# A change to a kernel

A Trainium2 kernel in raw Bass. Each change is traced through the code before it is run; then its result is given, and at the end why.

## The inputs

From the reference program:

~~~python
D_MODEL = 1024
BATCH = 1
SEQ = 1024
DEPTH = 1
SSD_HEADS = 8
SSD_HEAD_DIM = 64
SSD_INNER = SSD_HEADS * SSD_HEAD_DIM
SSD_GROUPS = 2
SSD_STATE = 128
SSD_CONV = 4
SSD_CHUNK = 128
SSD_XBC = SSD_INNER + 2 * SSD_GROUPS * SSD_STATE
DT_MIN = 0.001
DT_MAX = 0.1
MLA_HEADS = 8
MLA_NOPE = 64
MLA_ROPE = 32
MLA_QK = MLA_NOPE + MLA_ROPE
MLA_V = 64
MLA_Q_RANK = 256
MLA_KV_RANK = 128
MLA_INNER = MLA_HEADS * MLA_V
ROPE_THETA = 10000.0
ATTN_BLOCK = 128
MAX_POS_OFFSET = 4096
D_MIX = SSD_INNER + MLA_INNER
IN_SPLITS = (SSD_INNER, SSD_XBC, SSD_HEADS, MLA_Q_RANK, MLA_KV_RANK, MLA_ROPE)
D_IN_PROJ = sum(IN_SPLITS)
MOE_GROUPS = 4
MOE_EXPERTS_PER_GROUP = 8
MOE_EXPERTS = MOE_GROUPS * MOE_EXPERTS_PER_GROUP
MOE_TOP_K = 2
MOE_FF = 256
N_MOD = 6
EPS = 1e-6
kernel_name = "hymba_ssd_mla_hmoe_block"
~~~

The reference program's inputs, by name, type and shape:

~~~text
x: float32 [1, 1024, 1024]
c: float32 [1, 1024]
positions: int32 [1, 1024]
ada_w: float32 [1, 1024, 6144]
ada_b: float32 [1, 6144]
pre_norm_mix: float32 [1, 1024]
post_norm_mix: float32 [1, 1024]
pre_norm_ffn: float32 [1, 1024]
post_norm_ffn: float32 [1, 1024]
w_in: float32 [1, 1024, 1960]
conv_w: float32 [1, 4, 1024]
conv_b: float32 [1, 1024]
dt_bias: float32 [1, 8]
a_log: float32 [1, 8]
d_skip: float32 [1, 8]
ssd_norm: float32 [1, 512]
q_norm: float32 [1, 256]
w_uq: float32 [1, 256, 8, 96]
kv_norm: float32 [1, 128]
w_ukv: float32 [1, 128, 8, 128]
mla_out_norm: float32 [1, 512]
w_out: float32 [1, 1024, 1024]
w_group_router: float32 [1, 1024, 4]
b_group_router: float32 [1, 4]
w_expert_router: float32 [1, 1024, 32]
b_expert_router: float32 [1, 4, 8]
w_gate: float32 [1, 32, 1024, 256]
w_up: float32 [1, 32, 1024, 256]
w_down: float32 [1, 32, 256, 1024]
~~~

## The kernel

This version passes the check below. Parts that the changes do not touch are left out, as marked.

~~~python
import math
from contextlib import ExitStack
import numpy as np
import concourse.bass as bass
from concourse import mybir
F32 = mybir.dt.float32
BF16 = mybir.dt.bfloat16
I32 = mybir.dt.int32
ALU = mybir.AluOpType
ACT = mybir.ActivationFunctionType
AX_X = mybir.AxisListType.X
P = 128
# ... lines 13 to 18 left out
def hybrid_block(nc, x, c, positions, ada_w, ada_b, pre_norm_mix, post_norm_mix, pre_norm_ffn,
# ... lines 20 to 23 left out
    NT = T // P
    KC = D // P
    H = dt_bias.shape[1]
    TAPS, CH = conv_w.shape[1:]
    NCT = CH // P
    IN_SSD = ssd_norm.shape[1]
    HD = IN_SSD // H
    NX = IN_SSD // P
    G = (CH - IN_SSD) // (2 * P)
# ... lines 33 to 40 left out
    REST = H + RQ + RKV + ROPE
# ... lines 42 to 50 left out
    with ctx:
# ... lines 52 to 61 left out
        tri = keep("tri", [P, P])
# ... lines 63 to 88 left out
        dt_raw = keep("dt_raw", [P, NT, H])
        assert at[0] - FRONT >= 4 * D
        dtb = keep("dtb", [P, H])
        a_row = keep("a_row", [P, H])
        dsk = keep("dsk", [P, H])
# ... lines 94 to 115 left out
        def place(name, off, shape, dt=F32):
            return nc.alloc_sbuf_tensor_at(name, shape, dt, offset=REGION + off)
        W_IN_B = KC * w_in.shape[2] * 4
        R_A = 0
# ... lines 120 to 122 left out
        R_U = R_Z + NT * IN_SSD * 4
        LAT = REST - H
        R_S = R_U + NT * LAT * 4
        R_END = R_S + 24576
        w_x = place("w_x", R_A, [P, KC, CH])
        w_z = place("w_z", R_A + KC * CH * 4, [P, KC, IN_SSD])
        w_rest = place("w_rest", R_A + KC * (CH + IN_SSD) * 4, [P, KC, REST])
        hT = place("hT", R_HT, [P, KC, T])
        xbc = place("xbc", R_X, [P, NCT, T + PAD])
        zs = place("zs", R_Z, [P, NT, IN_SSD])
        u2 = place("u2", R_U, [P, NT, LAT])
        x_in = [place(f"x_in{i}", R_Z + 4096 * i if i < 7 else R_S + 16384, [P, D]) for i in range(NT)]
        acc = place("acc", R_S, [P, 2 * D])
        NQ = 4
        KQ = KC // NQ
        mod_rows4 = [place(f"mod_rows4{q}", R_S + 512 * q, [P, P]) for q in range(NQ)]
        first_rows = place("first_rows", R_S + 2048, [3 * KC, P])
        FIRST_OFF = [R_X + 8192 * i for i in range(4)] + [R_A + KC * CH * 4 + 8192 * i for i in range(3)] + [R_S + 8192]
        ada_first = [place(f"ada_first{i}", o, [P, KC // 2, 2, D // NQ]) for i, o in enumerate(FIRST_OFF)]
        ada_later = [place(f"ada_later{i}", R_S + 8192 * (i + 1), [P, 2 * D]) for i in range(2)]
        conv_tmp = [place(f"conv_tmp{i}", R_S + 16384 + 4096 * i, [P, T]) for i in range(2)]
        junk = place("junk", R_END, [P, D])
        ada_row = place("ada_row", R_U, [1, 2 * D])
        uq_nope = place("uq_nope", R_S + 8192, [P, QC, MH, NOPE])
        uq_pe = place("uq_pe", R_S + 12288, [P, QC, MH, ROPE])
        uk_nope = place("uk_nope", R_S, [P, MH, NOPE])
        uv_w = place("uv_w", R_S + 2048, [P, MH, V])
        RKC = QC + 1
        qT = [place(f"qT{h}", R_A + 4096 * h, [P, T]) for h in range(MH)]
        kT = [place(f"kT{h}", R_A + 32768 + 4096 * h, [P, T]) for h in range(MH)]
        y_mla = place("y_mla", R_A + 65536, [P, NT, INNER])
        cT = place("cT", R_HT + 4 * T, [P, RKC, T])
        k_rep = place("k_rep", R_S + 4096, [P, NT, P // ROPE, ROPE])
        v_sb = [place(f"v_sb{t}", (R_A + 81920 + 2048 * t) if t < 6 else (R_END + 2048 * (t - 6)), [P, MH, V]) for t in range(NT)]
        c_n = place("c_n", R_HT + 4 * T * (RKC + 1), [P, RKC, T])
        k_pe = place("k_pe", R_S + 19456, [P, NT, ROPE])
        rope_t = [place(f"rope_t{i}", R_S + 20480 + 512 * i, [P, MH, HR]) for i in range(4)]
        q_pe = [place(f"q_pe{i}", R_S + 22528 + 1024 * i, [P, MH * ROPE]) for i in range(2)]
        probs = [place(f"probs{i}", R_S + 4096 * i, [P, T]) for i in range(2)]
        probsT = [place(f"probsT{i}", R_S + 8192 + 4096 * i, [P, T]) for i in range(4)]
        o_sb = [place(f"o_sb{i}", R_U + 2048 * i, [P, HALF]) for i in range(2)]
        NH = NT * H
        w_out_sb = place("w_out_sb", R_A, [P, KC, D])
        wide2 = lambda name, off, n=2: [place(f"{name}{i}", off + 2048 * i, [P, IN_SSD]) for i in range(n)]
# ... lines 167 to 173 stand in the diff
        b_tok = [place(f"b_tok{i}", R_A + 61440 + 1024 * i, [P, G * P]) for i in range(2)]
        cb = [place(f"cb{i}", R_A + 63488 + 1024 * i, [P, G, P]) for i in range(2)]
        SLIM = R_U + 8192
        slim = [place(f"slim{i}", SLIM + 256 * i, [P, NT, H]) for i in range(14)]
        dt_x, dt_abs, dt_e, dt_s, dt_z, dt_r, dt_m, dt_all, adt, acs, tot, dec_in, dec_out, dec_all = slim
        big = lambda name, off: place(name, off, [P, D])
        h2_T = place("h2_T", R_A + 81920, [P, KC, P])
        cat = big("cat", R_A + 86016)
        cat_T = [place(f"cat_T{i}", o, [P, KC, P]) for i, o in enumerate((R_A + 90112, R_S))]
        h2 = [big(f"h2_{i}", R_U + 4096 * i) for i in range(2)]
        x2 = [big(f"x2_{i}", R_S + 4096 * (i + 1)) for i in range(2)]
        y_sc = big("y_sc", R_S + 12288)
# ... lines 186 to 191 stand in the diff
        LANE = HT
        front = lambda name, off, shape: nc.alloc_sbuf_tensor_at(name, shape, F32, offset=FRONT + off)
        logits = front("logits", 0, [P, NT, NG + E])
        both = front("both", 1152, [P, NT, E])
        before = front("before", 2176, [P, NT, E])
        lm, cand = (front(f"lm{i}", 3200 + 128 * i, [P, E]) for i in range(2))
        g_max = front("top0", 3584, [P, NT])
        code = front("code", 3680, [P, 1])
        g_code, g_mask = (front(f"g_code{i}", 3712 + 32 * i, [P, NG]) for i in range(2))
        rev = front("rev", 3776, [P, E])
        rank, high, lane = (front(f"rank{i}", 3904 + 64 * i, [P, 2, NT]) for i in range(3))
        g_ex = front("g_ex", 4096, [P, NT, NG])
        g_sum, e2, den = (front(f"den{i}", 4224 + 32 * i, [P, NT]) for i in range(3))
        top8 = front("top8", 4320, [P, NT, 8])
        at8 = nc.alloc_sbuf_tensor_at("at8", [P, 8], mybir.dt.uint32, offset=FRONT + 4576)
        R_RT = R_A + 161792
        R_XG = R_RT + 16384
        lane_oh = place("lane_oh", R_S + 16384, [P, 2, NT, LANE])
        lane_v = place("lane_v", R_A + 24576, [P, 2, NT - 1, LANE])
        lane_last = place("lane_last", R_A + 86016, [P, 2, LANE])
        h2_diag = place("h2_diag", R_A + 86016 + 2 * LANE * 4, [P, P])
        picked = place("picked", R_S + 20480, [P, 2, NT, E])
        prod = place("prod", R_S + 22528, [P, 2, NT, E])
        half_oh = place("half_oh", R_S + 12288, [P, 2, NT, 2 * NTILE])
        late = lambda name, i, shape: place(name, R_S + 4096 + 128 * i, shape)
        n_half, base_t, near32, incl, upto, off_row, off_hit = (late(f"late{i}", i, [P, E])[:, :] for i in range(7))
        he_f, off_f = (late(f"he{i}", 7 + i, [P, 1])[:, :] for i in range(2))
        base_j, half_j = (late(f"base_j{i}", 9 + i, [P, 2, NT]) for i in range(2))
        put_f = place("put_f", R_S + 4096 + 128 * 11, [P, NTILE])
        put_i = put_f.bitcast(I32)
        SLOT_PARTS = ((0, 0, NT), (1, 0, NT // 2), (1, NT // 2, NT))
        assert 4 * T <= 2 ** 23 and T & (T - 1) == 0
        HID_BANK = (4, 7)
        assert FF == FC * P and FC == len(HID_BANK)
        W_OFF = [R_A + 32768, R_A + 57344, R_A + 112640, R_A + 88064, R_A, R_A + 137216]
        assert len(W_OFF) == RING and all(o % 32 == 0 for o in W_OFF) and E * 4 == 128
        UNIT = 8
        SLOT = (2 * KC + 4 * FC) * FF // UNIT
        ring = place("ring", R_A, [P, (R_END + 4096) // (4 * UNIT), UNIT])
# ... lines 231 to 233 left out
        x_g = [place(f"x_g{i}", R_XG + 4096 * i, [P, D]) for i in range(2)]
        xg_T = [nc.alloc_sbuf_tensor_at(f"xg_T{i}", [P, KC, P], F32, offset=SPENT + 4096 * i) for i in range(2)]
        y_e = [place(f"y_e{i}", R_A + 24576 + 4096 * i, [P, D]) for i in range(2)]
        near_gu = place("near_gu", R_RT, [P, 2, KC * FF])
        near_dn = [nc.alloc_sbuf_tensor_at(f"near_dn{i}", [P, D], F32, offset=o) for i, o in enumerate((SPENT + 8192, FRONT))]
        hid_s = [place(f"hid_s{i}", R_A + 81920 + 1024 * i, [P, FF]) for i in range(2)]
        hid = [place(f"hid{i}", R_A + 83968 + 1024 * i, [P, FC, P]) for i in range(2)]
        hid_T = [place(f"hid_T{i}", R_A + 86016 + 1024 * i, [P, FC, P]) for i in range(2)]
        YG_OFF = [R_A + 8192 * i for i in range(NT)]
        YS_OFF = [R_A + 65536 + 4096 * i for i in range(4)] + [R_S + 4096 * i for i in range(4)]
        y_g = [place(f"y_g{i}", o, [P, 2, D]) for i, o in enumerate(YG_OFF)]
        y_sum = [place(f"y_sum{i}", o, [P, D]) for i, o in enumerate(YS_OFF)]
        PE_TILES = (1, 2, 3, 5, 6, 7)
        x2_all = place("x2_all", R_A + 88064, [P, NT, D])
        w_diag = place("w_diag", R_A + 120832, [P, 2 * len(PE_TILES), P])
        PS = ctx.enter_context(nc.psum_tensor("PS", [P, 8, HALF], F32))
        BANK = [PS[:, i, :] for i in range(8)]
        def on_pe(t):
            return sum(1 for v in PE_TILES if v < t)
        def pe_sum(t):
            n = PE_TILES.index(t) % 4 * 2
            return PS[:, n:n + 2, :].rearrange("p a n -> p (a n)")
        NAMES = """c_loaded small_loaded masks_made x_loaded0 x_loaded1 x_loaded2 x_loaded3 x_loaded4 x_loaded5 x_loaded6 x_loaded7
            win_x_loaded0 win_x_loaded1 win_x_loaded2 win_x_loaded3 win_rest_loaded ada_loaded0 ada_loaded1 hs_dve win_hi_loaded
            first_loaded0 first_loaded1 first_loaded2 first_loaded3 first_loaded4 first_loaded5 first_loaded6 first_loaded7
            first_copied first_turned first_small ada_row_loaded rows_loaded c_ready ada_step acc_ready mod1_ready mod_rows_ready
            mod_summed sq_done rstd_done xn_done xT_done hT_act hT_dve unit_done unit_act unit_dve z_done z_read
            rest_done rest_read conv_done conv_silu consts_T consts_read angle_done trig_done c_sq_done
            w_up_loaded kpe_step kpe_spread cn_done cT_done cT_read rope_step kn_done kn_act kn_dve qn_done qn_act qn_dve
            kpeT_done kpe_act kpe_dve kpe_copied pad_zeroed qpe_done qpeT_done qpe_act qpe_dve v_done v_read
            qk_done max_done exp_done pT_done pT_dve pT_act pv_done inv_done o_copied oT_done o_read dt_pos dt_exp a_exp adt_done cums_done cums_read cums_exp ssd_xT ssd_cb ssd_rows
            ssd_diag ssd_off ssd_state ssd_cbm ssd_arg ssd_xd ssd_xsk ssd_m ssd_y1 ssd_prev ssd_b ssd_exp
            ssd_xds ssd_prevd ssd_y ssd_offr fold_pool fold_pe fold_dve w_out_loaded ssd_ysum y_sq_done cat_done catT_done catT_act catT_dve yo_done
            yo_sq y_out x_res_loaded0 x_res_loaded1 x2_done x2_sq h2_half h2_done h2_stored0 h2_stored1 h2T_done
            h2T_act h2T_dve lg_done lg_read w_r_loaded rt_both w_loaded0 w_loaded1 w_loaded2 w_loaded3 w_loaded4 w_loaded5 pool_step dve_step""".split()
        S = {n: sem(n) for n in NAMES}
        LATE = """tx_done tx_act tx_dve gu_done silu_done hid_done th_done th_read dn_done ye_act ye_dve ye_stored0
# ... lines 271 to 277 stand in the diff
            hT_dve unit_done unit_act unit_dve z_done z_read rest_done rest_read conv_done conv_silu consts_T
            consts_read kpe_step kpe_spread cn_done cT_done cT_read rope_step kn_done kn_act kn_dve qn_done qn_act qn_dve
            kpeT_done kpe_act kpe_dve kpe_copied pad_zeroed qpe_done qpeT_done qpe_act qpe_dve v_done v_read w_up_loaded trig_done c_sq_done angle_done
            x_loaded2 x_loaded3 x_loaded4 x_loaded5 x_loaded6 x_loaded7 win_x_loaded1 win_x_loaded2 win_x_loaded3 qk_done max_done exp_done
            pT_done pT_dve pT_act pv_done oT_done""".split()
        S.update({new: S[old] for new, old in zip(LATE, EARLY, strict=False)})
        assert len(LATE) <= len(EARLY)
        block_in = nc.Block()
        block = block_in.__enter__()
        ROW0 = 2 * D
        PARTS = ada_w.shape[2] // ROW0
        ada_v = ada_w[0].rearrange("(p k) n -> p k n", k=KC)
        first_v = ada_w[0][:, 0:ROW0].rearrange("(p k) (s q f) -> p k s q f", k=KC, s=2, q=NQ)
        win_v = w_in[0].rearrange("(k p) n -> p k n", p=P)
        XC0, XC1 = IN_SSD, IN_SSD + CH
        col = lambda v: v[0].rearrange("(p k) -> p k", k=v.shape[1] // P)
        rows = lambda v, n=P: v.partition_broadcast(n)
        def ada_place(n):
            return ada_later[n % 2], n % 2, (n - KC) // 2 + 1
        SMALL = 12
        FIRST = HALF // P
        B1 = modc
        PAIRS = MH // 2
        UNITS = PAIRS * NT * 2
        QUAD = NT // 2
        GROUPS = UNITS // (2 * QUAD)
        QPE = MH * ROPE
        def unit(g):
            return g // (2 * NT), NT - 1 - g % (2 * NT) // 2, g % 2
        def wide_units(n):
            return sum(1 for g in range(n) if unit(g)[1] >= QUAD)
        def pe_rows(h):
            return slice(NOPE, QK) if h % 2 == 0 else slice(ROPE, NOPE)
        def nope_rows(h):
            return slice(h % 2 * NOPE, (h % 2 + 1) * NOPE)
        def depth(h):
            return QK if h % 2 == 0 else P
# ... lines 315 to 376 left out
        def _(pool):
            def link(ins):
                pool_steps[0] += 1
                ins.then_inc(S["pool_step"], 1)
                pool.wait_ge(S["pool_step"], pool_steps[0])
# ... lines 382 to 392 left out
            pool.affine_select(out=tri[:, :], in_=ones[:, :], pattern=[[1, P]], compare_op=ALU.is_ge,
# ... lines 394 to 404 left out
            for t_, v_ in ((G1, post_norm_mix), (A2, pre_norm_ffn), (G2, post_norm_ffn)):
                pool.dma_start(t_[:, :], rows(v_[0])).then_inc(S["rows_loaded"], 16)
# ... lines 407 to 422 left out
            link(pool.tensor_tensor(f(dt_x), dt_raw[:, :, :], dtb[:, :].unsqueeze(1).to_broadcast([P, NT, H]), ALU.add))
# ... lines 424 to 440 left out
            link(pool.tensor_tensor(f(adt), f(dt_all), a_row[:, :].unsqueeze(1).to_broadcast([P, NT, H]), ALU.mult))
# ... lines 442 to 459 left out
        def _(act):
# ... lines 461 to 496 left out
            act.dma_start(dtb[:, :], rows(dt_bias[0])).then_inc(S["small_loaded"], 16)
            act.dma_start(a_row[:, :], rows(a_log[0])).then_inc(S["small_loaded"], 16)
            act.dma_start(dsk[:, :], rows(d_skip[0])).then_inc(S["small_loaded"], 16)
            act.dma_start(qn_col[:, :], col(q_norm)).then_inc(S["small_loaded"], 16)
            act.dma_start(kvn_col[:, :], col(kv_norm)).then_inc(S["small_loaded"], 16)
            act.dma_start(rb_row[:, 0:NG], rows(b_group_router[0])).then_inc(S["small_loaded"], 16)
            act.dma_start(rb_row[:, NG:], rows(b_expert_router[0].rearrange("g e -> (g e)"))).then_inc(S["small_loaded"], 16)
# ... lines 504 to 523 left out
            for t in range(NT):
# ... lines 525 to 527 left out
                act.activation(zs[:, t, :], BANK[t % 2][:, 0:IN_SSD], ACT.Silu).then_inc(S["z_read"], 1)
# ... lines 529 to 591 left out
        def _(dve):
# ... lines 593 to 597 left out
            def link(ins):
                dve.wait_ge(S["dve_step"], mark(ins))
# ... lines 600 to 686 left out
            def mod_rows(part):
                dve.wait_ge(S["rows_loaded"], 48)
                first, second = ((G1, B2), (A2, G2))[part - 1]
                for q in range(4):
# ... lines 691 to 695 left out
                    elif part == 2 and q < 2:
# ... lines 697 to 739 left out
            for t in range(NT):
                dve.wait_ge(S["rest_done"], t + 1)
                dve.tensor_copy(dt_raw[:, t, :], BANK[6 + t % 2][:, 0:H])
                dve.tensor_copy(u2[:, t, :], BANK[6 + t % 2][:, H:REST]).then_inc(S["rest_read"], 1)
# ... lines 744 to 826 left out
        def _(pe):
# ... lines 828 to 876 left out
            def unit_part(n, k0, k1):
# ... lines 878 to 880 left out
                elif n == 4:
# ... lines 882 to 889 left out
            for q in range(NQ):
                for n in range(4):
                    unit_part(n, q * KQ, (q + 1) * KQ)
                    if q < NQ - 1:
# ... lines 894 to 896 left out
                        elif n == 2:
                            first_turn(q + 1)
                    elif n < 2:
# ... lines 900 to 916 left out
            def latent_T(t):
# ... lines 918 to 920 left out
                elif t >= 2:
# ... lines 922 to 926 left out
            for t in range(NT):
                if t >= 2:
                    pe.wait_ge(S["z_read"], t - 1)
                elif t == 0:
                    pe.wait_ge(S["consts_read"], 1)
                for k in range(KC):
                    last = pe.matmul(BANK[t % 2][:, 0:IN_SSD], hT[:, k, t * P:(t + 1) * P], w_z[:, k, :],
# ... lines 934 to 937 left out
                elif t == 0:
# ... lines 939 to 1065 left out
        HG = H // G
# ... lines 1067 to 1076 left out
        def load_gate_up(eng, e, r):
            load_gate(eng, e, r)
            load_up(eng, e, r)
        def load_expert(eng, e, r):
            load_gate_up(eng, e, r)
            load_down(eng, e, r)
        EB = NG
        ROUND = float(2 ** 23)
        FAR = 1.5 * ROUND
        STEPS = 23
        def gather(pool, n):
            pool.indirect_dma_start(x_g[n % 2][:, :], None, h2_rows,
                                    bass.IndirectOffsetOnAxis(ap=idx_i[:, n:n + 1], axis=0),
                                    bounds_check=T - 1, oob_is_err=False).then_inc(S[f"xg_loaded{n % 2}"], 16)
        def steps(eng, run):
            eng.wait_ge(S["pairs_made"], 1)
            n_steps = eng.snap(eng.value_load(free_i[0:1, E - 1:E], min_val=1, max_val=NTILE))
            run(0, STEPS)
            with eng.If(n_steps > STEPS):
                run(STEPS, NTILE)
        def slot_of(eng, m):
            a = eng.value_load(pair_i[m:m + 1, 0:1], min_val=0, max_val=max(W_OFF) // (4 * UNIT))
            return ring[:, bass.ds(a, SLOT), :].rearrange("p a b -> p (a b)")
        def tile(t):
            return 0 <= t < NT
        def out_bank(t):
            return 0 if t == NT - 1 else 6
        with nc.Block() as block:
            @block.sync
            def _(sp):
                def load_x(t):
                    if t >= 2:
                        sp.wait_ge(S["h2_half"], t - 1)
                        sp.wait_ge(S["h2T_done"], t - 1)
                        sp.wait_ge(S[f"x2_stored{t % 2}"], 16 * (t // 2))
                    sp.dma_start(x2[t % 2][:, :], x[0, t * P:(t + 1) * P, :]).then_inc(S[f"x_res_loaded{t % 2}"], 16)
# ... lines 1113 to 1121 stand in the diff
                        sp.wait_ge(S["cat_done"], NT)
                        load_down(sp, 1, 1)
                    sp.wait_ge(S["h2_done"], t + 1)
                    sp.dma_start(h2_rows[t * P:(t + 1) * P, :], h2[t % 2][:, :]).then_inc(S[f"h2_stored{t % 2}"], 16)
                    if t + 2 < NT:
                        load_x(t + 2)
                    if t == NT - 4:
                        sp.wait_ge(S["ssd_off"], NT - 1)
                        sp.wait_ge(S["ssd_m"], 2 * NT)
                        sp.wait_ge(S["cat_done"], 5)
                        load_expert(sp, 2, 2)
                        load_up(sp, 3, 3)
                        load_down(sp, 3, 3)
                        load_gate_up(sp, 1, 1)
                    if t == NT - 2:
                        sp.wait_ge(S["catT_done"], NT)
                        sp.wait_ge(S["yo_done"], NT - 1)
                        load_gate(sp, 3, 3)
                        sp.wait_ge(S["yo_done"], NT)
                        load_expert(sp, 4, 4)
                sp.wait_ge(S["h2_stored0"], 16 * NT // 2)
                load_gate(sp, 5, 5)
                sp.wait_ge(S["lg_done"], NT)
                load_down(sp, 5, 5)
                def landed(e):
                    for part in "wud":
                        sp.wait_ge(S[f"{part}_loaded{e % RING}"], 16 * (e // RING + 1))
                        sp.sem_inc(S[f"{part}_ready"], 1)
                def last_step(e):
                    return sp.value_load(free_i[0:1, e:e + 1], min_val=1, max_val=NTILE)
                for e in range(RING - 2):
                    landed(e)
                sp.wait_ge(S["h2_stored1"], 16 * NT // 2)
                sp.wait_ge(S["xg_loaded0"], 16)
                sp.wait_ge(S["xg_loaded1"], 16)
                load_up(sp, 5, 5)
# ... lines 1158 to 1195 left out
            def _(pool):
# ... lines 1197 to 1200 left out
                def decayed(ch):
# ... lines 1202 to 1204 left out
                    pool.tensor_tensor(heads(xds[ch % 2][:, :]), heads(xd[ch % 2][:, :]), by_head(dec_out[:, ch, :], HD),
                                       ALU.mult).then_inc(S["ssd_xds"], 1)
# ... lines 1207 to 1225 left out
                        inverse_root(pool, 3, t + 2, S["y_sq_done"], 2 * (t + 3), 2, "rstd_y")
                    if tile(t):
                        inverse_root(pool, 6, t, S["x2_sq"], t + 1, 1, "rstd_x2")
                    if 0 < t + 3 < NT - 1:
                        carried(t + 3)
                for u in range(2):
                    pool.wait_ge(S[f"h2_stored{u}"], 16 * NT // 2)
                pool.wait_ge(S["idx_read"], 1)
                gather(pool, 0)
                gather(pool, 1)
                def scatter(n):
                    b = n % 2
                    if n == 0:
                        pool.wait_ge(S["dst_read"], 1)
                    pool.wait_ge(S["ye_act"], n + 1)
                    pool.wait_ge(S["ye_dve"], n + 1)
                    pool.indirect_dma_start(y_rows, bass.IndirectOffsetOnAxis(ap=dst_i[:, n:n + 1], axis=0),
                                            y_e[b][:, :], None,
                                            bounds_check=2 * T - 1, oob_is_err=False).then_inc(S[f"ye_stored{b}"], 16)
                def run(lo, hi):
                    for n in range(lo, hi):
                        if n >= 2:
                            pool.wait_ge(S["tx_done"], n - 1)
                            gather(pool, n)
                        if n >= lo + 3:
                            scatter(n - 3)
                    for n in range(hi - 3, hi):
                        scatter(n)
                    for b in range(2):
                        pool.wait_ge(S[f"ye_stored{b}"], 16 * len(range(b, hi, 2)))
                steps(pool, run)
                for t in range(NT):
                    inverse_root(pool, 7, t, S["ysum_sq"], t + 1)
            @block.tensor
            def _(pe):
                adt_f = adt[:, :, :].rearrange("p t h -> p (t h)")
# ... lines 1262 to 1267 stand in the diff
                    for _ in range(n):
                        pe.matmul(BANK[bank][:, 0:P], ident[:, :], ones[:, :], start=True, stop=True)
# ... lines 1270 to 1275 stand in the diff
                        h = g * HG + j
                        last = pe.matmul(BANK[2][:, j * P:(j + 1) * P], adt[:, ch, h:h + 1].to_broadcast([P, P]),
                                         tri[:, :], start=True, stop=True)
                    last.then_inc(S["ssd_rows"], 1)
                def turned(ch):
                    if ch:
                        pe.wait_ge(S["ssd_prev"], ch)
                    for j in range(NX):
                        last = pe.transpose(BANK[0][:, j * P:(j + 1) * P], chan(j, ch), ident[:, :])
                    last.then_inc(S["ssd_xT"], 1)
                    if ch:
                        pe.wait_ge(S["ssd_b"], ch)
                        pe.wait_ge(S["ssd_cbm"], ch)
                    for g in range(G):
                        pe.transpose(BANK[1][:, g * P:(g + 1) * P], chan(NX + g, ch), ident[:, :])
                    for g in range(G):
                        last = pe.matmul(BANK[1][:, (G + g) * P:(G + g + 1) * P], chan(NX + g, ch), chan(NX + G + g, ch),
                                         start=True, stop=True)
                    last.then_inc(S["ssd_cb"], 1)
                def states(ch):
                    if ch:
                        pe.wait_ge(S["ssd_prev"], ch)
                        pe.wait_ge(S["ssd_y1"], ch)
                        for g in range(G):
                            last = pe.matmul(BANK[3][:, g * GC:(g + 1) * GC], chan(NX + G + g, ch),
                                             state[:, g * GC:(g + 1) * GC], start=True, stop=True)
                        last.then_inc(S["ssd_off"], 1)
                    if ch < NT - 1:
                        pe.wait_ge(S["ssd_b"], ch + 1)
                        pe.wait_ge(S["ssd_xsk"], ch + 1)
                        pe.wait_ge(S["ssd_xds"], ch + 1)
                        for g in range(G):
                            last = pe.matmul(BANK[0][:, g * GC:(g + 1) * GC], b_tok[ch % 2][:, g * P:(g + 1) * P],
                                             xds[ch % 2][:, g * GC:(g + 1) * GC], start=True, stop=True)
                        last.then_inc(S["ssd_state"], 1)
                def diagonal(ch):
                    pe.wait_ge(S["ssd_xd"], ch + 1)
                    if ch:
                        pe.wait_ge(S["ssd_offr"], ch)
                    for h in range(H):
                        if h % HG == 0:
                            pe.wait_ge(S["ssd_m"], 2 * ch + h // HG + 1)
                        last = pe.matmul(BANK[3][:, h * HD:(h + 1) * HD],
                                         decay[ch % 2 * 2 + h // HG][:, h % HG * P:(h % HG + 1) * P],
                                         xd[ch % 2][:, h * HD:(h + 1) * HD], start=True, stop=True)
                    last.then_inc(S["ssd_diag"], 1)
                def cat_T_of(t):
# ... lines 1323 to 1328 stand in the diff
                    if t >= 3:
                        pe.wait_ge(S["lg_read"], t - 2)
                    for k in range(KC):
                        last = pe.transpose(BANK[4 + k // 4][:, k % 4 * P:(k % 4 + 1) * P], cat[:, k::KC], ident[:, :])
                    last.then_inc(S["catT_done"], 1)
                def project(t, m0, m1):
                    for m in range(m0, m1):
                        j, k = m // KC, m % KC
                        if m == 0:
                            pe.wait_ge(S["catT_act"], t + 1)
                            pe.wait_ge(S["catT_dve"], t + 1)
                            if t == NT - 1:
                                pe.wait_ge(S["ssd_xsk"], NT)
                                pe.wait_ge(S["ssd_b"], NT)
                                pe.wait_ge(S["ssd_cbm"], NT)
                            elif t:
                                pe.wait_ge(S["y_out"], t)
                            else:
                                pe.wait_ge(S["cums_read"], 2)
                        last = pe.matmul(BANK[out_bank(t) + j], cat_T[t % 2][:, k, :],
                                         w_out_sb[:, k, j * HALF:(j + 1) * HALF], start=(k == 0), stop=(k == KC - 1))
                        if m == 2 * KC - 1:
                            last.then_inc(S["yo_done"], 1)
                def h2_T_of(t):
                    pe.wait_ge(S["x2_done"], t + 1)
                    pe.wait_ge(S["catT_act"], min(t + 3, NT))
                    pe.wait_ge(S["catT_dve"], min(t + 3, NT))
                    if t:
                        pe.wait_ge(S["lg_read"], t)
                    for k in range(KC):
                        last = pe.transpose(BANK[4 + k // 4][:, k % 4 * P:(k % 4 + 1) * P], x2[t % 2][:, k::KC], ident[:, :])
                        if k == KC // 2 - 1:
                            last.then_inc(S["x2T_half"], 1)
                    last.then_inc(S["h2T_done"], 1)
                def route(t):
                    pe.wait_ge(S["h2T_dve"], t + 1)
# ... lines 1365 to 1369 left out
                for t in range(-3, NT):
# ... lines 1371 to 1391 left out
                    if t == -3:
                        pe.wait_ge(S["cums_read"], 2)
# ... lines 1394 to 1422 left out
                pe.wait_ge(S["h2_scaled"], 1)
                for j in range(D // HALF):
                    last = pe.matmul(BANK[6 + j], h2_diag[:, :], y_sc[:, j * HALF:(j + 1) * HALF], start=False, stop=True)
                last.then_inc(S["h2_sum"], 1)
# ... lines 1427 to 1430 left out
                pe.matmul(BANK[2][:, 0:E], ones[:, :], both[:, NT - 1, :], start=False, stop=True).then_inc(S["counts_done"], 1)
                pe.matmul(BANK[3][:, 0:E], tri_lt[:, :], both[:, NT - 1, :], start=False, stop=True).then_inc(S["ranks_done"], 1)
                busy(5, 14)
                pe.wait_ge(S["h2_done"], NT)
                for i, (j, t0, t1) in enumerate(SLOT_PARTS):
                    pe.wait_ge(S["slots_done"], i + 1)
                    pe.wait_ge(S["lanes_scaled"], j + 1)
# ... lines 1438 to 1440 left out
                last.then_inc(S["idx_done"], 1)
# ... lines 1442 to 1525 left out
            def _(act):
                act.wait_ge(S["cums_read"], 3)
# ... lines 1528 to 1535 left out
                def exp_of(ch, g):
                    act.wait_ge(S["ssd_arg"], 2 * ch + g + 1)
                    d = decay[ch % 2 * 2 + g][:, :]
                    act.activation(d, d, ACT.Exp).then_inc(S["ssd_exp"], 1)
                def y_squares(t):
                    if t >= 2:
                        act.wait_ge(S["yo_sq"], t - 1)
                    elif t:
# ... lines 1544 to 1548 left out
                    act.activation(junk[:, 0:IN_SSD], zs[:, t, :], ACT.Square, scale=IN_SSD ** -0.5,
# ... lines 1550 to 1596 left out
                for j in range(2):
                    act.wait_ge(S["lanes_made"], j + 1)
                    for t in range(NT - 1):
                        last = act.activation(lane_v[:, j, t, :], lane_oh[:, j, t, :], ACT.Copy, scale=v_tab[:, j, t:t + 1])
                    last.then_inc(S["lanes_scaled"], 1)
                    if j == 0:
                        act.wait_ge(S["h2_sum"], 1)
                        act.wait_ge(S["h2_stored1"], 16 * (NT // 2 - 1))
                        act.activation(h2[1][:, :], PS[:, 6:8, :].rearrange("p a n -> p (a n)"), ACT.Copy).then_inc(S["h2_done"], 1)
                act.wait_ge(S["route_act"], 1)
                act.activation(g_ex[:, :, :], g_ex[:, :, :], ACT.Exp).then_inc(S["router_exp"], 1)
                act.wait_ge(S["route_act"], 2)
                act.activation(e2[:, :], e2[:, :], ACT.Exp).then_inc(S["router_exp"], 1)
# ... lines 1610 to 1631 left out
                def nearer(n, w, need):
# ... lines 1633 to 1638 left out
                    act.wait_ge(S["u_ready"], need)
                    act.sem_inc(S["u_here"], 1)
                def nearer_down(n, w, need):
                    act.wait_ge(S["d_ready"], need)
                    act.sem_inc(S["d_here"], 1)
# ... lines 1644 to 1653 left out
                    for n in range(lo, hi):
                        if n + 1 < hi:
                            src = source(n + 1)
                        silu(n)
                        if n + 1 < hi:
                            tx(n + 1)
                            nearer(n + 1, *src)
                        y_of(n)
                        if n + 1 < hi:
                            nearer_down(n + 1, *src)
                steps(act, run)
                def scaled(t):
                    act.wait_ge(S[f"yg_loaded{t}"], 16)
                    act.activation(y_sum[t][:, :], y_g[t][:, 0, :], ACT.Copy, scale=wts[:, 0, t:t + 1])\
                        .then_inc(S["ya_scaled"], 1)
                scaled(0)
                for t in range(NT):
                    if t + 1 < NT and t + 1 not in PE_TILES:
                        scaled(t + 1)
                    if t in PE_TILES:
                        act.wait_ge(S["ysum_pe"], PE_TILES.index(t) + 1)
                    else:
                        act.wait_ge(S["ysum_done"], t + 1 - on_pe(t))
                    if t:
                        act.wait_ge(S["ysum_sq"], t)
                    act.activation(junk[:, :], pe_sum(t) if t in PE_TILES else y_sum[t][:, :], ACT.Square, scale=D ** -0.5,
                                   accum_out=stat[:, 7, t:t + 1]).then_inc(S["ysum_sq"], 1)
            @block.vector
            def _(dve):
                def link(ins):
                    step_dve[0] += 1
                    ins.then_inc(S["dve_step"], 1)
                    dve.wait_ge(S["dve_step"], step_dve[0])
                dve.wait_ge(S["cums_done"], 1)
                flat = lambda t: t[:, :, :].rearrange("p t h -> p (t h)")
                heads = lambda v: v.rearrange("p (h d) -> p h d", d=HD)
                dve.tensor_copy(flat(acs), BANK[6][:, 0:NH]).then_inc(S["cums_read"], 1)
# ... lines 1691 to 1696 stand in the diff
                    dve.wait_ge(S["ssd_xT"], ch + 1)
                    if ch >= 2:
                        dve.wait_ge(S["ssd_diag"], ch - 1)
                        dve.wait_ge(S["ssd_xds"], ch - 1)
                    dve.tensor_tensor(heads(xd[ch % 2][:, :]), heads(BANK[0]), by_head(dt_all[:, ch, :], HD), ALU.mult)\
                        .then_inc(S["ssd_xd"], 1)
                def xsk_of(ch):
                    if ch >= 2:
                        dve.wait_ge(S["ssd_ysum"], ch - 1)
                    dve.tensor_tensor(heads(xsk[ch % 2][:, :]), heads(BANK[0]), by_head(dsk[:, :], HD), ALU.mult)\
                        .then_inc(S["ssd_xsk"], 1)
                def cb_of(ch):
                    dve.wait_ge(S["ssd_b"], ch + 1)
                    dve.tensor_tensor(cb[ch % 2][:, :, :], BANK[1][:, G * P:2 * G * P].rearrange("p (g l) -> p g l", g=G),
# ... lines 1711 to 1718 stand in the diff
                    if g == 0:
                        dve.wait_ge(S["ssd_cbm"], ch + 1)
                    d = decay[ch % 2 * 2 + g][:, :].rearrange("p (h l) -> p h l", l=P)
                    dve.wait_ge(S["ssd_exp"], 2 * ch + g + 1)
                    dve.tensor_tensor(d, d, cb[ch % 2][:, g:g + 1, :].to_broadcast([P, HG, P]), ALU.mult)\
                        .then_inc(S["ssd_m"], 1)
                def y_off(ch):
                    if ch == 1:
                        dve.wait_ge(S["cums_exp"], 1)
                    if ch >= 2:
                        dve.wait_ge(S["ssd_y"], ch - 1)
                    dve.wait_ge(S["ssd_off"], ch)
                    dve.tensor_tensor(heads(y_part[ch % 2][:, :]), heads(BANK[3]), by_head(dec_in[:, ch, :], HD), ALU.mult)\
                        .then_inc(S["ssd_offr"], 1)
                def state_of(ch):
                    dve.wait_ge(S["ssd_state"], ch + 1)
                    if ch:
                        dve.wait_ge(S["ssd_prevd"], ch)
                        dve.wait_ge(S["ssd_off"], ch)
                        ins = dve.tensor_tensor(state[:, :], BANK[0], state_d[:, :], ALU.add)
                    else:
                        ins = dve.tensor_copy(state[:, :], BANK[0])
                    ins.then_inc(S["ssd_prev"], 1)
                def y_diag(ch):
                    y = y_part[ch % 2][:, :]
                    dve.wait_ge(S["ssd_diag"], ch + 1)
                    if ch:
                        dve.wait_ge(S["ssd_offr"], ch)
                        ins = dve.tensor_tensor(y, BANK[3], y, ALU.add)
                    else:
                        ins = dve.tensor_copy(y, BANK[3])
                    ins.then_inc(S["ssd_y1"], 1)
                def joined(t):
                    dve.wait_ge(S["rstd_y"], t + 1)
                    if t:
                        dve.wait_ge(S["catT_done"], t)
                    dve.tensor_scalar(cat[:, 0:IN_SSD], zs[:, t, :], rstd[:, 3, t:t + 1], None, ALU.mult)
                    dve.tensor_scalar(cat[:, IN_SSD:], y_mla[:, t, :], rstd[:, 4, t:t + 1], None, ALU.mult)\
# ... lines 1757 to 1782 left out
                def h2T_half(t):
                    dve.wait_ge(S["x2T_half"], t + 1)
# ... lines 1785 to 1825 left out
                def lanes(j):
                    dve.tensor_tensor(lane_oh[:, j, 0:EARLY_T, :], iota_row[:, 0:LANE].unsqueeze(1).to_broadcast([P, EARLY_T, LANE]),
                                           lane[:, j, 0:EARLY_T].unsqueeze(2).to_broadcast([P, EARLY_T, LANE]), ALU.is_equal)\
                        .then_inc(S["lanes_made"], 1)
# ... lines 1830 to 1898 left out
                dve.tensor_scalar(h2_diag[:, :], ident[:, :], rstd[:, 6, NT - 1:NT], None, ALU.mult).then_inc(S["h2_scaled"], 1)
# ... lines 1900 to 1906 left out
                dve.wait_ge(S["counts_done"], 1)
                halves = mark(dve.tensor_scalar(n_half, BANK[2][:, 0:E], 1.0, 1.0 / HT, ALU.max, ALU.mult))
                dve.wait_ge(S["ranks_done"], 1)
# ... lines 1910 to 1933 left out
                for j, t0, t1 in SLOT_PARTS:
                    dve.tensor_tensor(half_oh[:, j, t0:t1, :], iota_row[:, 0:2 * NTILE].unsqueeze(1).to_broadcast([P, t1 - t0, 2 * NTILE]),
                                      half_j[:, j, t0:t1].unsqueeze(2).to_broadcast([P, t1 - t0, 2 * NTILE]), ALU.is_equal)\
                        .then_inc(S["slots_done"], 1)
                dve.wait_ge(S["idx_done"], 1)
# ... lines 1939 to 1941 left out
                dve.tensor_scalar(idx_i[:, :], put_i[:, :], 1, 2 * T - 1, ALU.logical_shift_right, ALU.bitwise_and).then_inc(S["idx_read"], 1)
                dve.tensor_scalar(dst_i[:, :], put_i[:, :], 4 * T - 1, None, ALU.bitwise_and).then_inc(S["dst_read"], 1)
                dve.tensor_tensor(g_ex[:, :, :], logits[:, :, 0:NG], wide(g_max, NG), ALU.subtract).then_inc(S["route_act"], 1)
                dve.tensor_tensor(e2[:, :], top8[:, :, 1], top8[:, :, 0], ALU.subtract).then_inc(S["route_act"], 1)
# ... lines 1946 to 1960 left out
                dve.wait_ge(S["router_exp"], 2)
# ... lines 1962 to 1993 left out
                def nearer(n, w):
                    dve.wait_ge(S["u_here"], n + 1)
# ... lines 1996 to 1998 left out
                def nearer_down(n, w):
                    dve.wait_ge(S["d_here"], n + 1)
# ... lines 2001 to 2048 left out
def kernel(**inputs):
# ... lines 2050 to 2055 left out
    for name in _INS:
        a = _np.ascontiguousarray(inputs[name])
        arrays[f"in_{name}_dram"] = a
        args.append(nc.dram_tensor(f"in_{name}_dram", a.shape, _mybir.dt.from_np(a.dtype), kind="ExternalInput").ap())
    shape = inputs["x"].shape
    args.append(nc.dram_tensor("out_0_dram", shape, _mybir.dt.float32, kind="ExternalOutput").ap())
# ... lines 2062 to 2064 left out
~~~

## The check

Each version is built for the chip and then run in the instruction-level simulator with its race detector on. The run must end, and the outputs must be finite and agree with the reference within bounds. A version can fail by a data race, a semaphore race, a deadlock, NaN or inf, wrong values, a read of memory that it has not written, or a refusal by the build. The simulator fills memory that was never written with NaN and refuses most reads of bytes that still belong to an earlier tile.

## Change 1, to the kernel above

~~~diff
--- before.py
+++ after.py
@@ -167,7 +167,8 @@
         xd = wide2("xd", R_A + 32768)
         xds = wide2("xds", R_A + 36864)
         xsk = wide2("xsk", R_A + 40960)
-        decay = wide2("decay", R_A + 45056, 4)
+        decay_pair = [place(f"decay_pair{i}", R_A + 45056 + 4096 * i, [P, 2 * IN_SSD]) for i in range(2)]
+        decay = [decay_pair[i // 2][:, i % 2 * IN_SSD:(i % 2 + 1) * IN_SSD] for i in range(4)]
         y_part = wide2("y_part", R_A + 53248)
         state = wide2("state", R_A + 57344, 1)[0]
         state_d = wide2("state_d", R_A + 59392, 1)[0]
@@ -186,6 +187,9 @@
         h2_rows = nc.dram_tensor("h2_rows", [T, D], F32).ap()
         y_rows = nc.dram_tensor("y_rows", [2 * T, D], F32).ap()
         x2_rows = nc.dram_tensor("x2_rows", [T, D], F32).ap()
+        acs_rows = nc.dram_tensor("acs_rows", [NT, H * P], F32).ap()
+        acs_T = place("acs_T", SLIM, [NH, P])
+        PE_ROWS = 2
         w_r = place("w_r", SLIM + 14 * 256, [P, KC, NG + E])
         fold = place("fold", R_U + 4096, [P, KC, P])
         fold_r = place("fold_r", R_U + 4096, [P, KC, NG + E])
@@ -271,7 +275,7 @@
             ye_stored1 w_ready tx_half x2_stored0 x2_stored1 x2_back near_half near_gu_act near_gu_dve near_dn_act near_dn_dve pair_step pairs_made xg_loaded0 xg_loaded1 ya_scaled ysum_done ysum_sq o_scaled o_done o_stored yg_loaded0 yg_loaded1 yg_loaded2
             yg_loaded3 yg_loaded4 yg_loaded5 yg_loaded6 yg_loaded7 moe_stored w_diag ysum_pe
             rstd_y rstd_yo rstd_x2 rank_early rev_made gate_done u_loaded0 u_loaded1 u_loaded2 u_loaded3 u_loaded4 u_loaded5
-            d_loaded0 d_loaded1 d_loaded2 d_loaded3 d_loaded4 d_loaded5 u_ready d_ready u_here d_here router_exp route_act ranks_done slots_done idx_done idx_read dst_read lanes_made lanes_scaled x2T_half counts_done h2_scaled h2_sum""".split()
+            d_loaded0 d_loaded1 d_loaded2 d_loaded3 d_loaded4 d_loaded5 u_ready d_ready u_here d_here router_exp route_act ranks_done slots_done idx_done idx_read dst_read lanes_made lanes_scaled x2T_half counts_done h2_scaled h2_sum acs_out rows_here0 rows_here1""".split()
         EARLY = """x_loaded0 x_loaded1 win_x_loaded0 win_rest_loaded ada_loaded0 ada_loaded1 first_loaded2 ada_row_loaded
             first_loaded0 first_loaded1 first_loaded3 first_loaded4 first_loaded5 first_loaded6 first_loaded7 first_copied first_turned
             c_ready ada_step acc_ready mod1_ready mod_rows_ready mod_summed sq_done xn_done xT_done hT_act
@@ -1113,9 +1117,20 @@
                 sp.dma_start(w_out_sb[:, :, :], w_out[0].rearrange("(p k) n -> p k n", k=KC)).then_inc(S["w_out_loaded"], 16)
                 load_x(0)
                 load_x(1)
+                def spread_rows(ch):
+                    sp.wait_ge(S["ssd_diag"], ch - 1)
+                    sp.dma_start(decay_pair[ch % 2][:, :], rows(acs_rows[ch])).then_inc(S[f"rows_here{ch % 2}"], 16)
+                sp.wait_ge(S["cums_read"], 4)
+                sp.wait_ge(S["ssd_xds"], 1)
+                sp.dma_start(acs_rows.rearrange("c (h l) -> (c h) l", l=P), acs_T[:, :]).then_inc(S["acs_out"], 16)
+                sp.wait_ge(S["acs_out"], 16)
+                spread_rows(2)
+                spread_rows(3)
                 for t in range(NT):
                     sp.wait_ge(S["x2_done"], t + 1)
                     sp.dma_start(x2_rows[t * P:(t + 1) * P, :], x2[t % 2][:, :]).then_inc(S[f"x2_stored{t % 2}"], 16)
+                    if t + 4 < NT:
+                        spread_rows(t + 4)
                     if t == NT - 3:
                         sp.wait_ge(S["ssd_y"], NT)
                         load_expert(sp, 0, 0)
@@ -1262,6 +1277,7 @@
                 pe.wait_ge(S["adt_done"], 1)
                 pe.matmul(BANK[6][:, 0:NH], tri[:, :], adt_f, start=True, stop=True)
                 pe.matmul(BANK[7][:, 0:NH], ones[:, :], adt_f, start=True, stop=True).then_inc(S["cums_done"], 1)
+                pe.matmul(BANK[4][0:NH, 0:P], adt_f, tri[:, :], start=True, stop=True).then_inc(S["cums_done"], 1)
                 pe.wait_ge(S["fold_pool"], 1)
                 pe.matmul(BANK[5][:, 0:NG + E], ones[:, :], fold_r[:, 0, :], start=True, stop=True).then_inc(S["fold_pe"], 1)
                 def busy(bank, n):
@@ -1270,6 +1286,8 @@
                 def chan(ct, ch):
                     return xbc[:, ct, PAD + ch * P:PAD + (ch + 1) * P]
                 def decay_rows(ch, g):
+                    if ch >= PE_ROWS:
+                        return
                     if ch or g:
                         pe.wait_ge(S["ssd_arg"], 2 * ch + g)
                     for j in range(HG):
@@ -1323,6 +1341,7 @@
                     pe.wait_ge(S["cat_done"], t + 1)
                     if t == 0:
                         pe.wait_ge(S["fold_dve"], 1)
+                        pe.wait_ge(S["cums_read"], 4)
                     if t:
                         pe.wait_ge(S["catT_act"], t)
                         pe.wait_ge(S["catT_dve"], t)
@@ -1691,6 +1710,8 @@
                 dve.tensor_copy(flat(tot), BANK[7][:, 0:NH]).then_inc(S["cums_read"], 1)
                 dve.wait_ge(S["cums_read"], 2)
                 dve.tensor_tensor(flat(dec_out), flat(tot), flat(acs), ALU.subtract).then_inc(S["cums_read"], 1)
+                dve.wait_ge(S["cums_done"], 2)
+                dve.tensor_copy(acs_T[:, :], BANK[4][0:NH, 0:P]).then_inc(S["cums_read"], 1)
                 dve.wait_ge(S["fold_pe"], 1)
                 dve.tensor_tensor(rb_row[:, :], BANK[5][:, 0:NG + E], rb_row[:, :], ALU.add).then_inc(S["fold_dve"], 1)
                 def xd_of(ch):
@@ -1711,8 +1732,12 @@
                                       tri[:, :].unsqueeze(1).to_broadcast([P, G, P]), ALU.mult).then_inc(S["ssd_cbm"], 1)
                 def arg_of(ch, g):
                     d = decay[ch % 2 * 2 + g][:, :]
-                    dve.wait_ge(S["ssd_rows"], 2 * ch + g + 1)
-                    link(dve.tensor_tensor(d.rearrange("p (h l) -> p h l", l=P), BANK[2].rearrange("p (h l) -> p h l", l=P),
+                    if ch < PE_ROWS:
+                        dve.wait_ge(S["ssd_rows"], 2 * ch + g + 1)
+                    elif g == 0:
+                        dve.wait_ge(S[f"rows_here{ch % 2}"], 16 * (ch // 2))
+                    spread = BANK[2] if ch < PE_ROWS else d
+                    link(dve.tensor_tensor(d.rearrange("p (h l) -> p h l", l=P), spread.rearrange("p (h l) -> p h l", l=P),
                                            by_head(acs[:, ch, g * HG:(g + 1) * HG], P), ALU.subtract))
                     dve.tensor_scalar(d, d, 0.0, None, ALU.min).then_inc(S["ssd_arg"], 1)
                 def masked(ch, g):
~~~

### Trace

1. Hunks in order.
 - `decay` becomes four 512-column slices of two `decay_pair` tensors at R_A+45056 and R_A+49152.
 - New names: DRAM `acs_rows` [8, 1024], SBUF `acs_T` [64, 128] at `SLIM`, and `PE_ROWS = 2`.
 - `LATE` gains `acs_out rows_here0 rows_here1`.
 - SP gains a store of `acs_T`, and `spread_rows` for chunks 2 and 3, then for t+4 in the tile loop.
 - PE gains a matmul into `BANK[4][0:NH, 0:P]` with a second `cums_done`.
 - `decay_rows` returns for ch >= 2.
 - `cat_T_of(0)` waits `cums_read` 4.
 - DVE copies bank 4 to `acs_T` (fourth `cums_read`).
 - `arg_of` reads `d` in place for ch >= 2, behind `rows_here`.

2. `decay_pair` layout. IN_SSD = 512, so one pair is 4096 bytes and the pairs cover R_A+45056 to R_A+53248, the same bytes as four 2048-byte tiles. `y_part` starts at R_A+53248. `decay[2]` is pair 1, columns 0 to 511, the old address. The users apply `[:, :]`, a column slice or `.rearrange("p (h l) -> p h l", l=P)`, all of which work on a slice. No byte moves.

3. Does `acs_T` damage a live tile? It takes 128*4 = 512 bytes from `SLIM`, exactly `slim[0]` and `slim[1]`, which are `dt_x` and `dt_abs` (256 bytes each). `fold` ends at R_U+8192 = `SLIM`, and `w_r` starts at SLIM+3584. `acs`, `tot`, `dec_*`, `dt_all` and `adt` are slots 7 to 13, untouched. `dt_x` and `dt_abs` feed `dt_all`, which feeds `adt` through the Pool `link` chain. PE waits `adt_done` before the matmul whose result DVE copies, so the printed chain puts the overwrite after the dt work. The middle dt lines are left out.

4. Semaphore names. The `LATE` lines hold 12, 24, 8, 12 and 23 names, 79 in all; the new ones are numbers 80 to 82. The `EARLY` lines hold 8, 9, 10, 11, 13, 15, 12 and 5, 83 in all. The assert gives 82 <= 83. The new names are appended, so no old pair shifts: `acs_out` is `pT_dve`, `rows_here0` is `pT_act`, `rows_here1` is `pv_done`. These are attention semaphores like `pT_done`, which already serves `h2_sum`. The clearing code is left out; nothing printed treats the three differently.

5. Values. The new matmul has lhsT `adt_f` [128, 64] and rhs `tri` [128, 128], so out[c*8+h, l] = sum over p of adt[p,c,h]*tri[p,l]. The old `decay_rows` put the same sum in column j*128+l on every partition. The store through `"c (h l) -> (c h) l"` puts row c*8+h at `acs_rows[c, h*128+l]`. `rows(acs_rows[ch])` repeats 1024 columns on 128 partitions; group g takes columns g*512 on, heads 4g to 4g+3, which matches `acs[:, ch, g * HG:(g + 1) * HG]`. The numbers agree.

6. Operand legality. The matmul writes fp32 to 64 partitions and 128 columns of one bank, with `start=True`. DVE copies fp32 PSUM to SBUF. The DMAs touch SBUF and DRAM only. `tensor_tensor` with `d` and `acs` has both SBUF inputs starting at partition 0, so the different-quadrant case that the Trainium skill warns of in its VectorE page does not arise. Output and first input coincide element for element. Legal.

7. Bank 4. Can a PE write meet the DVE read? PE increments `cums_done` to 2 on the matmul; DVE waits 2 and then copies with `cums_read` 4. The next printed PE write to bank 4 is `cat_T_of(0)`, which now waits `cums_read` 4; `h2_T_of` comes behind `catT_act` of at least 3. The fold matmul uses bank 5 and cums use 6 and 7. The PSUM page's bank-by-bank rule is met. The banks given to `busy` in the left-out loop cannot be checked.

8. Counts on `cums_read`: `acs` 1, `tot` 2, `dec_out` 3, `acs_T` 4, all by DVE in order. Waits of 2 and 3 still mean what they meant. `cums_done` 1 and 2 come from PE, whose matmuls complete in program order (Trainium skill, TensorE page). Closed by those increments.

9. SP chain, first trips. SP waits `cums_read` 4 before reading `acs_T`, increments `acs_out` by 16 and waits 16 before any row read, so the DRAM read-after-write is ordered by a full completion count, not by the queue. `spread_rows(2)` waits `ssd_diag` 1: `diagonal(0)` has finished with pair 0. That matmul waited on `ssd_m`, after `ssd_exp`, after `ssd_arg`, so every access by chunk 0 is behind it. `spread_rows(3)` waits 2. The middle trip, t = 2, has `spread_rows(6)` waiting `ssd_diag` 5; the last, t = 3, has chunk 7 waiting 6.

10. `rows_here` counts. Parity 0 gets 16, 32, 48 for chunks 2, 4, 6, and `arg_of` waits 16*(ch//2) = 16, 32, 48. Parity 1 does the same for 3, 5, 7. Could two DMAs share the count in flight? Chunk 4 is issued only after `ssd_diag` 3, which needs chunk 2's arg and hence its completed DMA. Group 1 comes after group 0 on DVE, so waiting once suffices. Closed.

11. Removed PE rows. `ssd_rows` ends at 4; its only printed waiter, `arg_of`, uses it for ch < 2. The skipped `ssd_arg` wait protected bank 2 between rows. The last bank 2 read is now `arg_of(1,1)`, and `diagonal(1)` on PE waits `ssd_m` 4, which lies behind it. Later bank 2 writes such as counts follow that.

12. Can SP cause a deadlock? Before the loop it waits `ssd_xds` 1 and `ssd_diag` 1 and 2. Those need chunks 0 and 1, whose rows come from PE, and nothing that SP issues after the waits; `w_out_sb` and both x tiles are already issued.

13. In the loop, chunk t+4 is issued after `x2_done` t+1. Does `x2_done` 1 need `arg_of(4)`? The PE and Pool loops run from -3: `carried(t + 3)` and `inverse_root(pool, 6, t, ...)` put state chunk t+3 beside tile t, and `h2_T_of(0)` needs only catT 0 to 2. By data, tile 0 needs chunk 0. If DVE places `arg_of(t+4)` in trip t ahead of tile t's x2, SP and DVE wait on each other; if it stands in trip t+1, or after x2, there is slack. The DVE loop order is left out, so no cycle is established.

14. End of the region. `load_expert(sp, 0, 0)` takes R_A+32768 to R_A+57344, over `decay_pair`, at t = 5 after `ssd_y` 8. Chunk 7's rows were issued at t = 3 and consumed before `ssd_y` 8. Ordered.

15. Weighing. Layout, values, counts and buffer reuse close on printed lines. The riskiest new access is the DMA into `decay_pair`, closed by `sp.wait_ge(S["ssd_diag"], ch - 1)` before it and `rows_here` after it. The residual doubt is a deadlock, if DVE asks for chunk t+4 before x2 of tile t. A pass is the forecast.

Verdict before the run: it passes the check (chance of passing: 75 in 100).

### Result

The version passed the check. It also gave the right result on a Trainium2 chip.

## Why change 1 passed

A near version read memory that it had not written, or went out of bounds:

~~~text
RuntimeError: Attempt to read data for sbuf tensor decay0_186 (id: 143) accessed memory that's potentially conflicting with
  - decay_pair0_190 (line 117, 
~~~

From that version to this one:

~~~diff
--- before.py
+++ after.py
@@ -168,6 +168,6 @@
         xds = wide2("xds", R_A + 36864)
         xsk = wide2("xsk", R_A + 40960)
-        decay = wide2("decay", R_A + 45056, 4)
         decay_pair = [place(f"decay_pair{i}", R_A + 45056 + 4096 * i, [P, 2 * IN_SSD]) for i in range(2)]
+        decay = [decay_pair[i // 2][:, i % 2 * IN_SSD:(i % 2 + 1) * IN_SSD] for i in range(4)]
         y_part = wide2("y_part", R_A + 53248)
         state = wide2("state", R_A + 57344, 1)[0]
~~~

The change fills the decay rows for chunks 2 to 7 by DMA into `decay_pair[ch % 2][:, :]`, while `arg_of` reads them through `d = decay[ch % 2 * 2 + g][:, :]` with `spread = ... else d`. The write and the read must therefore name one tensor. The line that keeps this right is `decay = [decay_pair[i // 2][:, i % 2 * IN_SSD:(i % 2 + 1) * IN_SSD] for i in range(4)]`: the four tiles are views of the two pairs.

The near version made `decay` with `wide2("decay", R_A + 45056, 4)` beside `decay_pair`, at the same bytes. Its message refuses a read of `decay0_186` because the memory conflicts with `decay_pair0_190`. The read is likely `arg_of(2, 0)`, the first in-place read after the first DMA. The rule is the check's, confirmed by the message: most reads are refused where the bytes now belong to another tile, even if the addresses agree. In the kernel before the change, each `decay` tile was written from `BANK[2]` under its own name and no `decay_pair` existed.

Ordering also holds: `sp.wait_ge(S["ssd_diag"], ch - 1)` frees the pair, and `rows_here` at 16, 32 and 48 per parity announces each full landing. No run of the near version on a chip is shown.

The trace in hindsight. The forecast was right. Steps 9 and 10 decided the ordering: `ssd_diag` 1, 2, 5 and 6 before chunks 2, 3, 6 and 7, and `rows_here` 16, 32, 48. Step 2 saw that `decay` slices `decay_pair` but closed on equal addresses; the near version had equal addresses and failed, so the shared tensor is the missing reason. The recount agrees: 79 plus 3 names against 83, 512 bytes for `acs_T`, slots R_A+32768 to R_A+57344. Steps 3, 4, 7 and 13 rested partly on left-out lines; the pass settles step 13's possible SP and DVE cycle for the simulator, and the good run on the chip shows no hang there.

To carry over. When a change fills a buffer through a wider tensor and reads it through narrower ones, check that the narrow ones are slices of the wide tensor and not separate tensors placed at the same bytes.
